# A change to a kernel

A Trainium2 kernel in raw Bass. Each change is traced through the code before it is run; then its result is given, and at the end why.

## The inputs

From the reference program:

~~~python
D_MODEL = 1024
BATCH = 1
SEQ = 256
DEPTH = 2
HEAD_DIM = 64
ROPE_THETA = 10000.0
RET_HEADS = 4
RET_DK = 64
RET_DV = 64
RET_CHUNK = 128
SWA_Q_HEADS = 6
SWA_KV_HEADS = 2
SWA_WINDOW = 128
SWA_BLOCK = 128
MLA_HEADS = 6
MLA_Q_RANK = 384
MLA_KV_RANK = 256
MLA_NOPE = 64
MLA_ROPE = 32
MLA_V = 64
MLA_BLOCK = 128
RET_W = RET_HEADS * RET_DV
SWA_W = SWA_Q_HEADS * HEAD_DIM
MLA_W = MLA_HEADS * MLA_V
D_MIX = RET_W + SWA_W + MLA_W
IN_SIZES = (
    RET_HEADS * RET_DK,
    RET_HEADS * RET_DK,
    RET_W,
    RET_W,
    SWA_Q_HEADS * HEAD_DIM,
    SWA_KV_HEADS * HEAD_DIM,
    SWA_KV_HEADS * HEAD_DIM,
    MLA_Q_RANK,
    MLA_KV_RANK,
    MLA_ROPE,
)
IN_COLS = sum(IN_SIZES)
N_EXPERTS = 16
N_GROUPS = 4
EXPERTS_PER_GROUP = N_EXPERTS // N_GROUPS
TOP_K = 2
D_EXPERT = 256
DEEPNORM_ALPHA = (2 * DEPTH) ** 0.25
DEEPNORM_BETA = (8 * DEPTH) ** -0.25
LN_EPS = 1e-5
RMS_EPS = 1e-6
NEG_INF = -1e30
N_HEADS = 8
N_KV_HEADS = 2
GQA_GROUP = N_HEADS // N_KV_HEADS
def setup_inputs(seed=0):
    out = dict(first_inputs(seed))
    for name, value in second_inputs(seed + 1).items():
        if name != "x":
            out[name + "_2"] = value
    return out
def setup_inputs(seed=0):
    import zlib
    import numpy as np
    out = dict(_drawn_inputs(seed))
    spreads = {}
    factors = {'ret_gn_w': 8.0,
     'swa_sinks': 8.0,
     'mla_q_norm_w': 5.607,
     'mla_kv_norm_w': 5.541,
     'b_gate_2': 8.0,
     'attn_sink_2': 23.925}
    for name, (base, spread) in spreads.items():
        noise = np.random.default_rng([zlib.crc32(name.encode()), seed]).standard_normal(out[name].shape)
        drawn = base * np.exp(spread * noise) if base else spread * noise
        out[name] = __import__('jax').numpy.asarray(drawn.astype(out[name].dtype))
    for name, factor in factors.items():
        out[name] = (out[name] * factor).astype(out[name].dtype)
    return out
~~~

## The kernel

This version passes the check below. Parts that the changes do not touch are left out, as marked.

~~~python
import numpy as np
import concourse.bass as bass
from concourse import mybir
from contextlib import ExitStack
F32 = mybir.dt.float32
F32R = mybir.dt.float32r
I32 = mybir.dt.int32
ACT = mybir.ActivationFunctionType
ALU = mybir.AluOpType
AX = mybir.AxisListType
P = 128
T = 256
NC = T // P
D = 1024
DK = D // P
DEPTH = 2
# ... lines 17 to 22 left out
KCAT = CQ
# ... lines 24 to 26 left out
MH, MD, MN, MR = 6, 96, 64, 32
NE, FE = 16, 256
# ... lines 29 to 31 left out
NU2 = 2816 // FE
POOLS = (2, 4, 8, 16)
GATES = (GB, GB + 512, GA, GA + 512)
RING = 3
SLAB = 2048
# ... lines 37 to 40 left out
MOE_RING, MOE_FIRST, MOE_OWN = 3 * RING + 5, 2, 2
# ... lines 42 to 50 left out
MOE_EARLY = MOE_OWN + MOE_FIRST
MOE_PLACES = [OWN_SLOT[s] if s < MOE_OWN else MOE_RING + s - MOE_OWN if s < MOE_EARLY else (s - MOE_EARLY) % MOE_RING for s in range(MOE)]
def moe_uses(slot):
    return MOE_PLACES.count(slot)
def moe_place(s):
    return MOE_PLACES[s], MOE_PLACES[:s].count(MOE_PLACES[s])
def first_use(slot):
# ... lines 58 to 63 stand in the diff
S2_OUT = S2_BR + 4
S2_FFN2 = S2_OUT + 4
S2 = S2_FFN2 + 3 * NU2
BASE2 = DEPTH * S1
assert S1 % RING == 0 and S2 % RING == 0
CONST = {}
def _constants():
    f = np.float32
    parts = []
# ... lines 73 to 76 left out
    def rotary(theta, d):
        inv = (f(theta) ** (-np.arange(0, d, 2, dtype=f) / f(d))).astype(f)
        ang = np.arange(T, dtype=f)[:, None] * inv[None]
        by_chunk = lambda t: t.reshape(NC, P, d // 2).transpose(1, 0, 2)
# ... lines 81 to 105 left out
    for w in POOLS:
        lo, hi = np.clip(t - w // 2, 0, T), np.clip(t + w // 2, 0, T)
# ... lines 108 to 123 left out
def job_table(jobs):
    at, count, release = {}, {}, []
    for n, (name, signal) in enumerate(jobs):
        at.setdefault(name, n)
        count[signal] = count.get(signal, 0) + 1
# ... lines 129 to 136 left out
class Signal:
    def __init__(self, sem, per_layer, first=0):
        self.sem, self.per_layer, self.first = sem, per_layer, first
    def after(self, l, n):
        return l * self.per_layer + (n + self.first)
def program(nc, a, out):
    ctx = ExitStack()
    with ctx:
        def sb(name, shape, dt=F32):
            return ctx.enter_context(nc.sbuf_tensor("sb_" + name, shape, dt))
        def signal(name, per_layer=0, first=0):
            return Signal(ctx.enter_context(nc.semaphore(name)), per_layer, first)
# ... lines 149 to 154 stand in the diff
        op_hi = sb("op_hi", [P, DK, T], F32R)
# ... lines 156 to 162 stand in the diff
        table = sb("table", [P, 2, D])
        rows_of = sb("rows_of", [COLS + 2 * DK * DEPTH, P])
        cols = sb("cols", [P, COLS])
# ... lines 166 to 178 left out
        with ExitStack() as turn:
            proj = turn.enter_context(nc.sbuf_tensor("sb_proj", [P, NC, IN2], F32))
            arena = turn.enter_context(nc.sbuf_tensor("sb_arena", [P, 11584], F32))
        unit_work = sb("unit_work", [P, 2 * NC * FE])
        xT = sb("xT", [P, DK, T])
        with ExitStack() as taken:
            xs_hi, xs_lo = (taken.enter_context(nc.sbuf_tensor("sb_" + name, [P, NC, DK, P], F32R)) for name in ("xs_hi", "xs_lo"))
        xT2, sums_of = sb("xT2", [P, DK, T]), sb("sums_of", [P, NC, D])
# ... lines 187 to 192 stand in the diff
        in_bank = lambda t: t.rearrange("p (c e n) -> p c e n", c=NC, e=8)
        by_expert = lambda t: t.rearrange("p (e c n) -> p c e n", c=NC, e=8)
        xg_flat = xg[:, :, :, :].rearrange("p h k n -> p (h k n)")
        moe = [None] * MOE_RING + [xg[:, 1, 4 * i:4 * i + 4, :].rearrange("p k n -> p (k n)") for i in range(MOE_FIRST)]
# ... lines 197 to 201 left out
        rw_tiles = rw[:, 0:DK * NE].rearrange("p (k n) -> p k n", k=DK)
# ... lines 203 to 210 left out
        ident = c("ident")
# ... lines 212 to 236 left out
        sg, av = (unit_work[:, o:o + NC * FE].rearrange("p (c n) -> p c n", c=NC) for o in (0, NC * FE))
# ... lines 238 to 249 left out
        def scratch():
            at = 0
# ... lines 252 to 268 left out
        order = take(32).rearrange("p (g n) -> p g n", g=8)
# ... lines 270 to 276 left out
        bank = [ctx.enter_context(nc.psum_tensor(f"bank{i}", [P, 512], F32)) for i in range(8)]
        TPB = 4
        HB, AB = 4, 6
        def first_up_bank(n0, ch):
            return bank[HB] if ch == 0 else bank[7] if n0 else bank[2]
        def by_quarter(ch, h, k):
            return bank[(6, 7, 0, 1)[2 * h + k // 2]][:, (k % 2) * P:(k % 2) * P + P]
        def ybank(ch, n):
            return bank[2 * ch + n]
# ... lines 286 to 289 left out
        x_in = [signal(f"x_in{ch}") for ch in range(NC)]
        ident_in, block_in, block2_in = signal("ident_in"), signal("block_in"), signal("block2_in")
        cols_in, small_in, set_up = signal("cols_in"), signal("small_in"), signal("set_up")
        stored = signal("stored")
        raw_in = [[signal(f"raw_in{i}_{half}") for half in range(2)] for i in range(RING)]
        hi_made, lo_made, slab_done = signal("hi_made"), signal("lo_made"), signal("slab_done")
        rw_summed, rw_total, rw_centred = signal("rw_summed"), signal("rw_total"), signal("rw_centred")
# ... lines 297 to 303 stand in the diff
            ("blk_c0", 5, 0), ("proj", 10, 0), ("ss_raw", 4, 0), ("ssq", 1, 0), ("rstd", 1, 0), ("latT", 3, 0),
            ("lat_hi", 3, 0), ("lat_lo", 3, 0), ("mla_q", 4, 0), ("mla_kv", 8, 0),
            ("sk2", 1, 0), ("mla_rot", 1, 0), ("ret_rot", 1, 0),
# ... lines 307 to 312 left out
            ("gathered", 2 * DK, 0), ("xg_a", 4, 0), ("xg_d", 12, 0), ("gates", 1, 0), ("slot", PAIRS, 0), ("of_slot", PAIRS, 0),
# ... lines 314 to 316 left out
        ):
            F[name] = signal("f_" + name, n, first)
        G = {}
        for name, n, first in (
            ("x_ready", 12, 2), ("cur", 1, 0), ("opT", 16, 0), ("op_hi", 16, 0), ("op_lo", 16, 0),
            ("ss", 3, 0), ("rstd", 3, 0), ("q_c0", 7, 0), ("proj", 6, 0), ("gate_in", 8, 0),
            ("gate", 4, 0), ("k_rot", 1, 0), ("rot", 1, 0), ("job", len(JOBS2), 0), ("copied", 13, 0),
            ("masked", 8, 0), ("mix_hi", 4, 0), ("mix_lo", 4, 0), ("negm", 2, 0), ("exped", 2, 0),
            ("probs", 2, 0), ("br_c0", 2, 0), ("z", 4, 0), ("br_out", 1, 0), ("out_c0", 2, 0),
# ... lines 326 to 331 stand in the diff
        final_scaled, final_a, final_d = signal("final_scaled"), signal("final_a"), signal("final_d")
        def slab_number(base, per_layer, l, j):
            return l * per_layer + (j + base)
        def halves(buffers, first, second):
            return [[t[:, o:o + n] for t in buffers] for o, n in ((0, first), (HALF, second))]
        def split_hi(act, raw_count, number, slot, first=HALF, second=HALF, parts=(0, 1)):
            for i, (r, h) in enumerate(halves((raw[slot], whi[slot]), first, second)):
                if i not in parts:
                    continue
                if i == 0:
                    act.wait_ge(slab_done.sem, number + 1)
                act.wait_ge(raw_in[slot][i].sem, raw_count)
                nc.scalar.activation(h, r, ACT.Copy).then_inc(hi_made.sem, 1)
        def split_lo(dve, number, slot, first=HALF, second=HALF, parts=(0, 1), on=nc.vector):
            for i, (r, h, o) in enumerate(halves((raw[slot], whi[slot], wlo[slot]), first, second)):
                if i not in parts:
                    continue
                dve.wait_ge(hi_made.sem, number * 2 + (i + 1))
                on.tensor_tensor(o, r, h.bitcast(F32), ALU.subtract).then_inc(lo_made.sem, 1)
        def products(ps, hi, lo, wh, wl, first, last):
            nc.tensor.matmul(ps, hi, wh, start=first, stop=False)
            nc.tensor.matmul(ps, hi, wl, start=False, stop=False)
            return nc.tensor.matmul(ps, lo, wh, start=False, stop=last)
        def moe_done(engine, l, s, layers_ago=0):
            done = F["done_b" if s % 2 else "done_a"]
# ... lines 357 to 366 left out
        def _(sp):
# ... lines 368 to 371 left out
            def load(number, slot, pieces, at_once=False):
                if at_once:
                    sp.wait_ge(lo_made.sem, number * 2 + 2)
                for i in (1, 0) if at_once else (0, 1):
                    if not at_once:
                        sp.wait_ge(lo_made.sem, number * 2 + (i + 1))
                    dst, src = pieces[i]
# ... lines 379 to 393 left out
            for l in range(DEPTH):
# ... lines 395 to 413 left out
                def expert_slab(s, free):
# ... lines 415 to 419 left out
                    slot = moe_place(s)[0]
                    dst = moe[slot][:, :]
                    if n < 4:
                        e, h = 2 * p + n % 2, n // 2
                        w = a["exp_w_gate_up"][bass.ds(l, 1), e:e + 1, 512 * h:512 * h + 512, :].rearrange("l e (p j) n -> p (l e j n)", j=4)
                    else:
# ... lines 426 to 432 stand in the diff
                    sp.wait_ge(F["x_ready"].sem, F["x_ready"].after(l, 0))
                    sp.dma_start(table[:, i, :], a[name][bass.ds(l, 1), :].to_broadcast([P, D])).then_inc(F["table"].sem, 16)
                for i in range(4):
                    put(S1_OUT + i, a["w_out"], 512 * (i // 2), 4, 512 * (i % 2), 512)
                expert_slab(first_use(BLOCK_SLOT), lambda: sp.wait_ge(F["weighted"].sem, F["weighted"].after(l, RH)))
                for i in range(RING):
                    number = slab_number(0, S1, l, S1 - RING + i)
                    expert_slab(first_use(RAW_SLOT[i]), lambda: sp.wait_ge(lo_made.sem, number * 2 + (2 + 2 * RING)))
                number = slab_number(0, S1, l, S1_OUT)
                for s in range(MOE_OWN, MOE_EARLY):
                    expert_slab(s, lambda: sp.wait_ge(slab_done.sem, number + (1 + RING)))
                expert_slab(first_use(TAIL_SLOT), lambda: None)
                for i in range(RING):
                    number = slab_number(0, S1, l, S1 - RING + i)
                    expert_slab(first_use(WHI_SLOT[i]), lambda: sp.wait_ge(slab_done.sem, number + (1 + RING)))
                    expert_slab(first_use(WLO_SLOT[i]), lambda: None)
                expert_slab(first_use(XT_SLOT), lambda: sp.wait_ge(F["logit"].sem, F["logit"].after(l, 8)))
                for i, name in enumerate(("ln2_g", "ln2_b")):
                    sp.wait_ge(F["ln1"].sem, F["ln1"].after(l, 4))
                    sp.dma_start(table[:, i, :], a[name][bass.ds(l, 1), :].to_broadcast([P, D])).then_inc(F["table"].sem, 16)
                for s in range(max(first_use(slot) for slot in range(MOE_RING - MOE_OWN)) + 1, MOE):
                    slot, use = moe_place(s)
                    before = [n for n in range(s) if moe_place(n) == (slot, use - 1)][0]
# ... lines 456 to 511 left out
        def _(pool):
# ... lines 513 to 552 left out
            for l in range(DEPTH):
# ... lines 554 to 565 left out
                for ch in range(NC):
# ... lines 567 to 572 left out
                    dst = proj[:, ch, KCAT:KCAT + 576].rearrange("p (h d) -> p h d", d=MD)[:, :, 64:96]
# ... lines 574 to 584 left out
                pool.wait_ge(F["ret_var"].sem, F["ret_var"].after(l, 1))
                nc.gpsimd.tensor_tensor(gn[:, 16:24], gn[:, 8:16], half[:, 0:8], ALU.pow).then_inc(F["ret_rstd"].sem, 1)
                for n in range(4):
                    if n == 1:
                        for h in range(2):
                            pool.wait_ge(F["xs_hi"].sem, F["xs_hi"].after(l, h + 1))
                            lo, hi = (t[:, 0, 4 * h:4 * h + 4, :] for t in (xs_lo, xs_hi))
                            v = x[:, 0, 512 * h:512 * h + 512].rearrange("p (q j) -> p j q", j=4)
                            nc.gpsimd.tensor_tensor(lo, v, hi.bitcast(F32), ALU.subtract).then_inc(F["xs_lo0"].sem, 1)
                    if n == 2:
                        moe_done(pool, l, last_use(WLO_SLOT[1]))
                        pool.wait_ge(lo_made.sem, 2 * RING + 2 * slab_number(0, S1, l + 1, 1) + 1)
                        split_lo(pool, slab_number(0, S1, l + 1, 1), 1, parts=(1,), on=nc.gpsimd)
                    pool.wait_ge(F["ln_var"].sem, F["ln_var"].after(l, n + 1))
                    nc.gpsimd.tensor_tensor(lrstd[:, n % 2:n % 2 + 1], lve[:, n % 2:n % 2 + 1], half[:, 0:1], ALU.pow).then_inc(F["ln_rstd"].sem, 1)
                moe_done(pool, l, last_use(BLOCK_SLOT))
                block = slice(COMMON, COMMON + PER_BLOCK) if l < DEPTH - 1 else slice(COMMON + PER_BLOCK, COMMON + 2 * PER_BLOCK)
                pool.dma_start(per_block[:], a["constants"][:, block]).then_inc(block_in.sem, 16)
            for ch in range(NC):
                pool.wait_ge(F["x_ready"].sem, F["x_ready"].after(DEPTH, 2 * ch - 2))
                pool.sem_inc(G["x_ready"].sem, 1)
            def rms(l, stage):
                pool.wait_ge(G["ss"].sem, G["ss"].after(l, stage + 1))
                nc.gpsimd.tensor_tensor(rms2, ss2, half[:, 0:2], ALU.pow).then_inc(G["rstd"].sem, 1)
            pool.wait_ge(first_ss.sem, 1)
# ... lines 610 to 618 stand in the diff
                for ch in range(NC):
                    qk = proj[:, ch, AQ:AQ + 640].rearrange("p (h d) -> p h d", d=HD)
                    tabs = [t[:, ch:ch + 1, :].to_broadcast([P, 10, 8]) for t in cs]
                    tmp = [t[:, 0:80].rearrange("p (h d) -> p h d", d=8) for t in (rot3, rot4)]
                    rotate(qk[:, :, 0:8], qk[:, :, 8:16], *tabs, *tmp)
                    src = proj[:, ch, AK:AK + 128].rearrange("p (g d) -> p g d", g=AG)
                    for e in range(2):
                        nc.gpsimd.tensor_copy(ak2[:, ch, :, e, :], src)
# ... lines 627 to 632 stand in the diff
        @block.tensor
        def _(pe):
            pe.wait_ge(ident_in.sem, 16)
            def wait(S, name, l, n):
                pe.wait_ge(S[name].sem, S[name].after(l, n))
            def slab_ready(number):
                pe.wait_ge(lo_made.sem, number * 2 + 2 * (1 + RING))
            def tile(slot, n, half, k, c0, width):
                o = (k * n if k < half else HALF + (k - half) * n) + c0
                return whi[slot][:, o:o + width], wlo[slot][:, o:o + width]
            def tile_pair(slot, k):
                return (t[slot][:, :].rearrange("p (i k n) -> p i k n", i=2, n=FE)[:, :, k, :] for t in (whi, wlo))
            def slab(number, slot, n, tiles, dst, opening, closing, c0_signal=None, hi=op_hi, lo=op_lo, before=None, paired=False, first_half=False):
                if not first_half:
                    slab_ready(number)
                for ch in range(NC):
                    for k, t in enumerate(tiles):
# ... lines 650 to 653 left out
                        if first_half and ch == 0 and k == 1:
                            pe.wait_ge(lo_made.sem, number * 2 + (1 + 2 * RING))
                        if first_half and ch == 0 and k == len(tiles) // 2:
                            slab_ready(number)
                        tok = slice(ch * P, ch * P + P)
# ... lines 659 to 674 left out
            def slabs_by_chunk(number, slot, dst, c0_signal, before, paired, hi_ready=None):
                for ch in range(NC):
                    for s in range(2):
                        at = (slot + s) % RING
# ... lines 679 to 690 left out
                        for k in range(4):
                            t = 4 * s + k
                            before(ch, t)
                            tok = slice(ch * P, ch * P + P)
                            w = tile_pair(at, k) if paired else tile(at, 512, 2, k, 0, 512)
                            i = products(dst(ch), op_hi[:, t, tok], op_lo[:, t, tok], *w, t == 0, t == DK - 1)
                        if ch == 1:
                            i.then_inc(slab_done.sem, 1)
                    if ch == 0:
                        i.then_inc(c0_signal.sem, 1)
            def unit_up(number, slot, h_signal, before, paired, to=lambda ch: bank[HB + ch][:, :], between=None):
                slab(number, slot, 512, range(0, 4), to, True, False, before=before, paired=paired)
# ... lines 703 to 716 stand in the diff
                    if final and between is not None:
# ... lines 718 to 756 stand in the diff
                def take(self):
                    n, self.n = self.n, self.n + 1
                    if n >= 4:
                        name, count = self.release[n - 4]
                        wait(self.S, name, self.l, count)
                    return bank[4 + n % 4]
                def done(self, i):
# ... lines 764 to 773 left out
            for l in range(DEPTH):
                jobs = Jobs(F, l, RELEASE1)
                num = lambda j: slab_number(0, S1, l, j)
                def x_transposed(ch, halves_of=range(2)):
                    def ready(h):
                        if l > 0:
                            wait(F, "x_ready", l, 2 * ch + h - 3)
                        elif h == 0:
                            pe.wait_ge(x_in[ch].sem, 16)
                    transposes_c(F, ch, ready, halves_of=halves_of)
                def x_ready(*turns):
                    def before(ch, t):
# ... lines 786 to 791 left out
                def block1(b, j, before=None, halves=range(2), first_half=False):
                    n = BLOCKS1[b][1]
                    at = 2 * (b % 2)
# ... lines 795 to 947 left out
                for ch in range(NC):
                    for nh in range(2):
# ... lines 950 to 955 left out
                        for k in range(4):
                            tok = slice(ch * P, ch * P + P)
# ... lines 958 to 984 left out
                before, ones = c("before"), c("ones")
                both = hot.rearrange("p c e -> p (c e)")
                nc.tensor.matmul(b[:, 0:NC * NE], before, both, start=True, stop=True).then_inc(F["ranked"].sem, 1)
# ... lines 988 to 992 left out
                def gather(half, k, b, ch):
                    to = in_slot[:, ch, 8 * half:8 * half + 8, :].rearrange("p e n -> p (e n)")
# ... lines 995 to 997 left out
                def early_gather():
# ... lines 999 to 1005 left out
                    wait(F, "xs_lo", l, 2)
                    for k, (name, n) in zip(range(4, DK), (("xg_a", 1), ("xg_d", 1), ("xg_a", 2), ("xg_a", 3))):
                        wait(F, name, l, n)
# ... lines 1009 to 1017 stand in the diff
                def pair_up(p):
                    if p:
                        wait(F, "aT_out", l, p)
                    if p == 4:
                        wait(F, "xg_d", l, 12)
                    for h in range(2):
                        w = expert_slabs(up_slab(p, h))
                        for k in range(4):
# ... lines 1026 to 1029 left out
                            for e, r in enumerate(streams):
# ... lines 1031 to 1033 left out
                                if k == 3:
                                    i.then_inc(F[done[e]].sem, 1)
                def pair_slots(p):
# ... lines 1037 to 1043 left out
                    for ch, r in enumerate(streams):
                        to = in_slot[:, ch, 2 * p:2 * p + 2, :].rearrange("p e n -> p (e n)").bitcast(F32)
                        i = nc.tensor.matmul(bank[5][r, 0:P + NE], to, pick[:, ch, :], start=True, stop=True)
                    i.then_inc(F["slot"].sem, 1)
# ... lines 1048 to 1061 left out
                    i.then_inc(F["aT"].sem, 1)
# ... lines 1063 to 1102 left out
                    i.then_inc(F["aT"].sem, 1)
# ... lines 1104 to 1157 left out
                    pe.sem_inc(F["slot"].sem, PAIRS)
# ... lines 1159 to 1165 left out
            for l in range(DEPTH):
# ... lines 1167 to 1297 left out
                for i in range(4):
                    h, nh = i // 2, i % 2
                    hi, lo = ((lat_hi, lat_lo), (op_hi, op_lo))[h]
# ... lines 1301 to 1312 left out
        def _(act):
            def wait(S, name, l, n):
                act.wait_ge(S[name].sem, S[name].after(l, n))
            def hi1(l, j, parts=(0, 1)):
                n = l * S1 + j
                split_hi(act, count1(l, j), n, j % RING, *WIDTH1.get(j, WHOLE), parts=parts)
            def hi2(l, j):
                split_hi(act, count2(l, j), slab_number(BASE2, S2, l, j), j % RING)
# ... lines 1321 to 1329 stand in the diff
                            wait(S, "h_c0", l, u + (n0 + 1))
                        else:
# ... lines 1332 to 1355 stand in the diff
            def operand_hi_c(S, l, n0, banks, order=((0, 0), (0, 1), (1, 0), (1, 1)), hi=op_hi):
                for n, (ch, h) in enumerate(order):
                    wait(S, "opT", l, n0 + n + 1)
                    nc.scalar.activation(hi[:, 4 * h:4 * h + 4, ch * P:ch * P + P], bank[banks + 2 * ch + h][:, :].rearrange("p (k t) -> p k t", k=4),
                                         ACT.Copy).then_inc(S["op_hi"].sem, 1)
            for l in range(DEPTH):
                def block_out(b, j):
                    c0, n = BLOCKS1[b]
                    at = 2 * (b % 2)
                    for ch in range(NC):
                        if ch == 0:
                            wait(F, "blk_c0", l, b + 1)
                        else:
                            act.wait_ge(slab_done.sem, slab_number(0, S1, l, j + 1) + 1 + RING)
                        nc.scalar.activation(proj[:, ch, c0:c0 + n], bank[at + ch][:, 0:n], ACT.Copy).then_inc(F["proj"].sem, 1)
                def copies(dst, n0, count0):
                    for n, (d, rows, width) in enumerate(dst):
                        wait(F, "job", l, n0 + n + 1)
                        nc.scalar.activation(d, bank[4 + (n0 + n) % 4][0:rows, 0:width], ACT.Copy).then_inc(F["copied"].sem, 1)
# ... lines 1375 to 1422 left out
                    i.then_inc(F["lat_hi"].sem, 1)
# ... lines 1424 to 1575 left out
                        i.then_inc(G["op_hi"].sem, 1)
# ... lines 1577 to 1588 left out
                        i.then_inc(G["op_hi"].sem, 1)
# ... lines 1590 to 1681 left out
            def square(part, ch, o, n, to):
                act.wait_ge(G["x_ready"].sem, G["x_ready"].after(DEPTH - 1, 8 + part))
                act.drain()
                nc.scalar.activation(proj[:, ch, GA + o:GA + o + n], x[:, ch, o:o + n], ACT.Square, accum_out=ss_raw2[:, to:to + 1]).then_inc(G["ss_raw"].sem, 1)
# ... lines 1686 to 1688 left out
            for ch, nh in ((0, 0), (1, 1)):
# ... lines 1690 to 1692 left out
                nc.scalar.activation(v, v, ACT.Copy, scale=rms2[:, ch:ch + 1]).then_inc(final_a.sem, 1)
        @block.vector
        def _(dve):
            tt, ts, stt = nc.vector.tensor_tensor, nc.vector.tensor_scalar, nc.vector.scalar_tensor_tensor
            def wait(S, name, l, n):
                dve.wait_ge(S[name].sem, S[name].after(l, n))
            def lo1(l, j, parts=(0, 1)):
                split_lo(dve, l * S1 + j, j % RING, *WIDTH1.get(j, WHOLE), parts=parts)
            def lo2(l, j):
                split_lo(dve, slab_number(BASE2, S2, l, j), j % RING)
            def slab_is_done(number):
                dve.wait_ge(slab_done.sem, number + 1 + RING)
            def units_lo(S, l, base, per_layer, j0, count, n0, col):
                def ahead(j_fixed, u, parts=(0, 1)):
                    split_lo(dve, l * per_layer + u * 3 + (base + j_fixed), j_fixed % RING, parts=parts)
                def activations(u, chunks=range(NC), of=lambda ch: bank[HB + ch]):
                    for ch in chunks:
# ... lines 1710 to 1734 stand in the diff
                    wait(S, "op_hi", l, n0 + n + 1)
                    part = (slice(None), slice(4 * h, 4 * h + 4), slice(ch * P, ch * P + P))
                    tt(lo[part], bank[banks + 2 * ch + h][:, :].rearrange("p (k t) -> p k t", k=4), hi[part].bitcast(F32),
                       ALU.subtract).then_inc(S["op_lo"].sem, 1)
            def scaled_lo(ch, halves_of=range(2)):
                for h in halves_of:
                    dve.wait_ge(part_hi.sem, 2 * ch + h + 1)
                    for k in range(4):
                        if k == 2:
                            dve.wait_ge(G["op_hi"].sem, G["op_hi"].after(0, 2 * ch + h + 1))
                        t, tok = 4 * h + k, slice(ch * P, ch * P + P)
# ... lines 1746 to 1749 left out
                    i.then_inc(G["op_lo"].sem, 1)
            def row_max(dst, src):
                nc.vector.tensor_reduce(dst, src, axis=AX.X, op=ALU.max, negate=True)
            def layer_columns(l, vectors, cur, row):
                at = 0
                for _, n in vectors:
                    i = nc.vector.tensor_copy(cur[:, at:at + n], cols[:, bass.ds(l * n + row, n)])
                    at, row = at + n, row + DEPTH * n
# ... lines 1758 to 1799 left out
                    i.then_inc(F["lat_lo"].sem, 1)
# ... lines 1801 to 2057 left out
                        i.then_inc(G["op_lo"].sem, 1)
# ... lines 2059 to 2265 left out
~~~

## The check

Each version is built for the chip and then run in the instruction-level simulator with its race detector on. The run must end, and the outputs must be finite and agree with the reference within bounds. A version can fail by a data race, a semaphore race, a deadlock, NaN or inf, wrong values, a read of memory that it has not written, or a refusal by the build. The simulator fills memory that was never written with NaN and refuses most reads of bytes that still belong to an earlier tile. The race detector takes semaphore waits and drains, with what follows from them, as order. Queue order serves between TensorE's matmuls and transposes, except in the row-tile case below; on another engine it does not order a compute instruction's write after an earlier compute instruction's read, whatever the distance. It also counts as data races, when nothing orders them, two engines on one PSUM bank and 32-partition quadrant, reads included; two matmuls from different row tiles of one tiling mode into one bank and quadrant; and two Pool instructions in which different Q7 cores both read or both write the same 16 partitions, the cores being counted from each operand's start partition. A wait on an engine's compute instruction covers its earlier compute instructions. Most reads of SBUF or PSUM bytes last written under another tensor's name are refused, padding included.

## Change 1, to the kernel above

~~~diff
--- before.py
+++ after.py
@@ -58,6 +58,11 @@
     return MOE_PLACES.index(slot)
 def last_use(slot):
     return MOE - 1 - MOE_PLACES[::-1].index(slot)
+NS = NU2 - 1
+A21, A11, A12, A22, S1_OF_A, S2_OF_A, S3_OF_A, S4_OF_A = range(8)
+T2_OF_B, T3_OF_B, T1_OF_B, T4_OF_B = range(4)
+FAST = {1: (A11, (0, 0), None, 3), 2: (A12, (1, 0), None, 0), 3: (S4_OF_A, (1, 1), None, 1), 4: (A22, None, T4_OF_B, 2),
+        5: (S1_OF_A, None, T1_OF_B, 7), 6: (S2_OF_A, None, T2_OF_B, 5), 7: (S3_OF_A, None, T3_OF_B, 6)}
 S2_Q = 3 * NU2
 S2_KV, S2_P, S2_GATE = S2_Q + 2, S2_Q + 3, S2_Q + 5
 S2_BR = S2_GATE + 8
@@ -149,6 +154,7 @@
         with ExitStack() as dense:
             ring = lambda name, dt: [dense.enter_context(nc.sbuf_tensor(f"sb_{name}{i}", [P, SLAB], dt)) for i in range(RING)]
             raw, whi, wlo = ring("raw", F32), ring("whi", F32R), ring("wlo", F32R)
+            t_hi, t_lo = (dense.enter_context(nc.sbuf_tensor(f"sb_{name}", [P, 4, 512], F32R)) for name in ("t_hi", "t_lo"))
         slabs = [sb(f"moe{i}", [P, SLAB]) for i in range(3 * RING)]
         own = [sb(f"own{i}", [P, SLAB]) for i in range(MOE_OWN)]
         x = sb("x", [P, NC, D])
@@ -156,7 +162,6 @@
         op_lo = sb("op_lo", [P, DK, T], F32R)
         lat_hi = sb("lat_hi", [P, 5, T], F32R)
         lat_lo = sb("lat_lo", [P, 5, T], F32R)
-        act_hi, act_lo = lat_hi[:, 0:2, :], lat_lo[:, 0:2, :]
         last_hi, last_lo = lat_hi[:, 2:4, :], lat_lo[:, 2:4, :]
         const = sb("const", [P, COMMON])
         per_block = sb("per_block", [P, PER_BLOCK])
@@ -187,6 +192,11 @@
         in_slot = sb("in_slot", [P, NC, NE, SEATS], F32R)
         y_hi, y_lo = (t[:, :, :].rearrange("p (b k) t -> p b (k t)", b=2) for t in (op_hi, op_lo))
         pair_y = [tuple(y[:, p % 2, :] for y in (y_hi, y_lo)) for p in range(PAIRS)]
+        with ExitStack() as fast:
+            t_raw = fast.enter_context(nc.sbuf_tensor("sb_t_raw", [P, 4, 512], F32))
+            a_parts = fast.enter_context(nc.sbuf_tensor("sb_a_parts", [P, 8, P], F32))
+            mix_a_hi, mix_a_lo = (fast.enter_context(nc.sbuf_tensor(f"sb_{name}", [P, 7, P], F32R)) for name in ("mix_a_hi", "mix_a_lo"))
+            joint = fast.enter_context(nc.sbuf_tensor("sb_joint", [P, 3, 512], F32))
         xg = sb("xg", [P, 2, DK, 8 * CAP])
         tail = sb("tail", [P, SLAB])
         of_slot = [lat_hi[:, p, 0:P] if p < 5 else lat_lo[:, p - 5, 0:P] for p in range(PAIRS)]
@@ -297,7 +307,7 @@
         first_hi, first_lo = signal("first_hi"), signal("first_lo")
         part_hi, part_lo = signal("part_hi"), signal("part_lo")
         first_ss, first_rstd = signal("first_ss"), signal("first_rstd")
-        moe_in = [signal(f"moe_in{i}", 16 * moe_uses(i)) for i in range(MOE_RING + MOE_FIRST)]
+        moe_in = [signal(f"moe_in{i}", 32 * moe_uses(i)) for i in range(0, MOE_RING + MOE_FIRST, 2)]
         F = {}
         for name, n, first in (
             ("x_ready", 4, 2), ("cols", 1, 0), ("cur", 1, 0), ("opT", 8, 0), ("op_hi", 4, 0), ("op_lo", 4, 0),
@@ -326,6 +336,7 @@
             ("bgate", 16, 0), ("poolw", 16, 0), ("ss_raw", 6, 0),
             ("h_c0", 2 * NU2, 0), ("sg", 4 * NU2, 0), ("a", 4 * NU2, 0),
             ("aT", 2 * NU2, 0), ("a_hi", 2 * NU2, 0), ("a_lo", 2 * NU2, 0), ("y_part", 6, 0),
+            ("direct_hi", 2 * NS, 0), ("t_made", 2 * NS, 0), ("a_in", 2 * NS, 0), ("s_made", 2 * NS, 0),
         ):
             G[name] = signal("g_" + name, n, first)
         final_ss, final_rstd = signal("final_ss"), signal("final_rstd")
@@ -426,7 +437,7 @@
                         e = 2 * (p - 1) + n % 2
                         w = a["exp_w_down"][bass.ds(l, 1), e:e + 1, :, :].rearrange("l e (p j) n -> p (l e j n)", j=2)
                     free()
-                    sp.dma_start(dst, w).then_inc(moe_in[slot].sem, 16)
+                    sp.dma_start(dst, w).then_inc(moe_in[slot // 2].sem, 16)
                 for s in range(MOE_OWN):
                     expert_slab(s, lambda: moe_done(sp, l, last_use(OWN_SLOT[s]), 1))
                 for i, name in enumerate(("ln1_g", "ln1_b")):
@@ -610,9 +621,27 @@
             nc.gpsimd.tensor_tensor(rms2[:, 0:1], ss2[:, 0:1], half[:, 0:1], ALU.pow).then_inc(first_rstd.sem, 1)
             pool.wait_ge(G["ss"].sem, G["ss"].after(0, 1))
             nc.gpsimd.tensor_tensor(rms2[:, 1:2], ss2[:, 1:2], half[:, 0:1], ALU.pow).then_inc(G["rstd"].sem, 1)
+            def weight_sums(l, j0, run):
+                slot = (j0 + 4) % RING
+                b11, b12, b21, b22 = (raw[slot][:, o:o + 512] for o in range(0, SLAB, 512))
+                t1, t2, t3, t4 = (t_raw[:, i, :] for i in (T1_OF_B, T2_OF_B, T3_OF_B, T4_OF_B))
+                tt = nc.gpsimd.tensor_tensor
+                def unit(u):
+                    for i in range(2):
+                        pool.wait_ge(raw_in[slot][i].sem, l * (16 * S2 // RING) + u * 16 + 16 * ((BASE2 + j0 + 4) // RING + 1))
+                    pool.wait_ge(lo_made.sem, slab_number(BASE2, S2, l, u * 3 + (j0 + 1)) * 2 + 2 + 2 * RING)
+                    tt(t1, b12, b11, ALU.subtract)
+                    tt(t3, b22, b12, ALU.subtract)
+                    pool.drain()
+                    tt(t2, b22, t1, ALU.subtract)
+                    pool.drain()
+                    tt(t4, b21, t2, ALU.subtract).then_inc(G["t_made"].sem, 1)
+                with pool.Fori(0, NS) as u:
+                    unit(u)
             for l in range(DEPTH):
                 if l > 0:
                     rms(l, 0)
+                weight_sums(l, 0, 0)
                 rms(l, 1)
                 pool.wait_ge(G["proj"].sem, G["proj"].after(l, 4))
                 cs = [c(n + "_r16").rearrange("p (c d) -> p c d", c=NC) for n in ("cos", "sin")]
@@ -627,6 +656,7 @@
                 pool.drain()
                 pool.sem_inc(G["rot"].sem, 1)
                 rms(l, 2)
+                weight_sums(l, S2_FFN2, 1)
             for ch in range(NC):
                 pool.wait_ge(final_ss.sem, ch + 1)
                 nc.gpsimd.tensor_tensor(rms2[:, ch:ch + 1], ss2[:, ch:ch + 1], half[:, 0:1], ALU.pow).then_inc(final_rstd.sem, 1)
@@ -703,14 +733,28 @@
                 if between is not None:
                     between()
                 slab(number + 1, (slot + 1) % RING, 512, range(4, 8), to, False, True, h_signal, before=before, paired=paired)
-            def unit_transposes(S, l, before, n):
-                pe.wait_ge(S["a"].sem, S["a"].after(l, 2 * n))
-                for f in range(2):
-                    for ch in range(NC):
-                        i = nc.tensor.transpose(bank[AB][:, f * T + ch * P:f * T + ch * P + P], av[:, ch, f * P:f * P + P], ident)
-                i.then_inc(S["aT"].sem, 1)
-            def unit_down(S, l, number, slot, n, parts, closing=False, hi=act_hi, lo=act_lo, ends=None, done=True, between=None, opening=False):
-                pe.wait_ge(S["a_lo"].sem, S["a_lo"].after(l, n))
+            def unit_transposes(S, l, n, to, order):
+                wait(S, "a", l, 2 * n)
+                for i, (ch, f) in enumerate(order):
+                    t = nc.tensor.transpose(to[:, i * P:i * P + P], av[:, ch, f * P:f * P + P], ident)
+                t.then_inc(S["aT"].sem, 1)
+            def up_by_chunk(S, l, number, slot, u, n0, banks, ready, between):
+                for ch in range(NC):
+                    ready(ch)
+                    for s in range(2):
+                        at = (slot + s) % RING
+                        if ch == 0:
+                            slab_ready(number + s)
+                        for k in range(4):
+                            t, tok = 4 * s + k, slice(ch * P, ch * P + P)
+                            i = products(banks(ch)[:, :], op_hi[:, t, tok], op_lo[:, t, tok], *tile_pair(at, k), t == 0, t == DK - 1)
+                        if ch == 1:
+                            i.then_inc(slab_done.sem, 1)
+                    if ch == 0:
+                        i.then_inc(S["h_c0"].sem, 1)
+                        between()
+            def last_down(S, l, number, slot, n, parts, between):
+                wait(S, "a_lo", l, n)
                 slab_ready(number)
                 for m, (ch, nh) in enumerate(parts):
                     final = m == len(parts) - 1
@@ -718,39 +762,73 @@
                         between()
                     for k in range(2):
                         tok = slice(ch * P, ch * P + P)
-                        i = products(ybank(ch, nh)[:, :], hi[:, k, tok], lo[:, k, tok],
-                                     *tile(slot, D, 1, k, 512 * nh, 512), opening and k == 0, closing and k == 1)
-                    if ends is not None and not final:
-                        i.then_inc(ends.sem, 1)
-                if done:
-                    i.then_inc(slab_done.sem, 1)
+                        i = products(ybank(ch, nh)[:, :], last_hi[:, k, tok], last_lo[:, k, tok],
+                                     *tile(slot, D, 1, k, 512 * nh, 512), (ch, nh) == (1, 1) and k == 0, k == 1)
+                    if not final:
+                        i.then_inc(S["y_part"].sem, 1)
+                i.then_inc(slab_done.sem, 1)
+            def fast_down(slot, names, opening=False, closing=False):
+                for name in names:
+                    of_a, direct, of_b, b = FAST[name]
+                    w = tile(slot, D, 1, direct[0], 512 * direct[1], 512) if direct else (t_hi[:, of_b, :], t_lo[:, of_b, :])
+                    i = products(bank[b][:, :], mix_a_hi[:, of_a - 1, :], mix_a_lo[:, of_a - 1, :], *w, opening, closing)
+                return i
             def open_residual(ch, halves_of=range(2)):
                 for nh in halves_of:
                     nc.tensor.matmul(ybank(ch, nh)[:, :], c("alpha"), x[:, ch, 512 * nh:512 * nh + 512], start=True, stop=False)
             by_chunk, by_half = ((0, 0), (0, 1), (1, 0), (1, 1)), ((0, 0), (1, 0), (0, 1), (1, 1))
             def units(S, l, base, per_layer, j0, count, n0, before, parts, between=None, paired=True):
                 num = lambda j: slab_number(base, per_layer, l, j)
+                run = n0 // NU2
+                mixed, plain = ((1, 0), (0, 0), (0, 1), (1, 1)), ((0, 0), (1, 0), (0, 1), (1, 1))
+                up_slot, down_slot = (j0 + 2) % RING, (j0 + 4) % RING
                 first_up = lambda ch: first_up_bank(n0, ch)[:, :]
                 if l == 0 and j0 == 0:
                     slabs_by_chunk(num(0), 0, first_up, S["h_c0"], before, paired)
                 else:
                     unit_up(num(j0), j0 % RING, S["h_c0"], before, paired, to=first_up)
-                wait(S, "a", l, 2 * n0 + 1)
-                unit_up(num(j0 + 2), (j0 + 2) % RING, S["h_c0"], None, paired,
-                        between=lambda: unit_transposes(S, l, 0, n0 + 1))
-                unit_down(S, l, num(j0 + 4), (j0 + 4) % RING, n0 + 1, by_chunk, opening=True)
-                unit_transposes(S, l, 0, n0 + 2)
+                def a_ready(u):
+                    wait(S, "a_lo", l, u + n0)
+                def second_ready(ch):
+                    if ch == 0:
+                        wait(S, "a", l, 2 * n0 + 1)
+                up_by_chunk(S, l, num(j0 + 2), up_slot, 1, n0, lambda ch: bank[HB + ch], second_ready,
+                            lambda: unit_transposes(S, l, n0 + 1, first_up_bank(n0, 1), mixed))
+                a_ready(1)
+                fast_down(down_slot, (1, 2, 3), True)
+                slab_ready(num(j0 + 4))
+                fast_down(down_slot, (5,), True)
+                unit_transposes(S, l, n0 + 2, bank[HB], mixed)
+                fast_down(down_slot, (4, 6, 7), True).then_inc(slab_done.sem, 1)
+                def up_ready(u):
+                    def ready(ch):
+                        if ch == 0:
+                            wait(S, "a_in", l, u + run * NS)
+                        else:
+                            wait(S, "a", l, u * 2 + (2 * n0 + 1))
+                    return ready
                 with pe.Fori(2, count - 1) as u:
+                    def first_part():
+                        a_ready(u)
+                        fast_down(down_slot, (1, 2, 3))
                     j = u * 3 + (j0 - 1)
-                    unit_up(num(j), (j0 + 2) % RING, S["h_c0"], None, paired)
-                    unit_down(S, l, num(j + 2), (j0 + 4) % RING, u + n0, by_chunk)
-                    unit_transposes(S, l, 0, u + (n0 + 1))
-                j = j0 + 3 * count - 4
-                unit_up(num(j), (j0 + 2) % RING, S["h_c0"], None, paired)
-                unit_down(S, l, num(j + 2), (j0 + 4) % RING, n0 + count - 1, by_chunk[0:2], done=False)
-                unit_transposes(S, l, 0, n0 + count)
-                unit_down(S, l, num(j + 2), (j0 + 4) % RING, n0 + count - 1, by_chunk[2:4])
-                unit_down(S, l, num(j + 3), (j0 + 5) % RING, n0 + count, parts, True, last_hi, last_lo, S["y_part"], between=between)
+                    up_by_chunk(S, l, num(j), up_slot, u, n0, lambda ch: bank[HB], up_ready(u), first_part)
+                    slab_ready(num(j + 2))
+                    fast_down(down_slot, (4, 5))
+                    unit_transposes(S, l, u + (n0 + 1), bank[HB], mixed)
+                    fast_down(down_slot, (6, 7)).then_inc(slab_done.sem, 1)
+                u = count - 1
+                j = j0 + 3 * u - 1
+                def last_parts():
+                    a_ready(u)
+                    slab_ready(num(j + 2))
+                    fast_down(down_slot, (1, 6, 7), closing=True)
+                up_by_chunk(S, l, num(j), up_slot, u, n0, lambda ch: bank[HB], up_ready(u), last_parts)
+                fast_down(down_slot, (5,), closing=True)
+                fast_down(down_slot, (2,))
+                unit_transposes(S, l, n0 + count, bank[HB], plain)
+                fast_down(down_slot, (3, 4)).then_inc(slab_done.sem, 1)
+                last_down(S, l, num(j + 3), (j0 + 5) % RING, n0 + count, parts, between)
             class Jobs:
                 def __init__(self, S, l, release):
                     self.S, self.l, self.release, self.n = S, l, release, 0
@@ -1009,9 +1087,9 @@
                         gather(0, k, gather_bank(k), 0)
                         gather(0, k, gather_bank(k), 1).then_inc(F["gathered"].sem, 1)
                 def expert_slabs(s):
-                    for n in (s, s + 1):
-                        slot, use = moe_place(n)
-                        pe.wait_ge(moe_in[slot].sem, moe_in[slot].after(l, 16 * (use + 1)))
+                    slot, use = moe_place(s)
+                    assert moe_place(s + 1) == (slot + 1, use) and slot % 2 == 0
+                    pe.wait_ge(moe_in[slot // 2].sem, moe_in[slot // 2].after(l, 32 * (use + 1)))
                     return [moe[moe_place(n)[0]] for n in (s, s + 1)]
                 streams = (slice(0, CAP), slice(CAP, P))
                 done = ("done_a", "done_b")
@@ -1321,9 +1399,9 @@
             def units_hi(S, l, base, per_layer, j0, count, n0, col, more=True, second=lambda: None):
                 num = lambda j: slab_number(base, per_layer, l, j)
                 ring = per_layer // RING
-                def ahead(j_fixed, u):
+                def ahead(j_fixed, u, parts=(0, 1)):
                     split_hi(act, l * (16 * ring) + u * 16 + 16 * (base // RING + j_fixed // RING + 1),
-                             l * per_layer + u * 3 + (base + j_fixed), j_fixed % RING)
+                             l * per_layer + u * 3 + (base + j_fixed), j_fixed % RING, parts=parts)
                 def silu(u, last_slab, chunks=range(NC), of=lambda ch: bank[HB + ch]):
                     for ch in chunks:
                         if ch == 0:
@@ -1332,24 +1410,58 @@
                             act.wait_ge(slab_done.sem, last_slab + 1 + RING)
                         nc.scalar.activation(sg[:, ch, :], of(ch)[:, 0:FE], ACT.Silu,
                                              scale=1.0 if col is None else col(ch)).then_inc(S["sg"].sem, 1)
+                run = n0 // NU2
+                slot = (j0 + 4) % RING
+                def direct_hi(u):
+                    for i, part in enumerate((slice(0, 512), slice(D, 2 * D))):
+                        act.wait_ge(raw_in[slot][i].sem, l * (16 * ring) + u * 16 + 16 * (base // RING + (j0 + 4) // RING + 1))
+                        last = nc.scalar.activation(whi[slot][:, part], raw[slot][:, part], ACT.Copy)
+                    last.then_inc(S["direct_hi"].sem, 1)
+                def t_part(part):
+                    nc.scalar.activation(t_hi[:, 2 * part:2 * part + 2, :], t_raw[:, 2 * part:2 * part + 2, :], ACT.Copy).then_inc(hi_made.sem, 1)
+                def operands_hi(u):
+                    act.wait_ge(slab_done.sem, num(u * 3 + (j0 + 4)) + 1)
+                    wait(S, "t_made", l, u + (run * NS + 1))
+                    t_part(0)
+                    wait(S, "s_made", l, u + (run * NS + 1))
+                    nc.scalar.activation(mix_a_hi[:, :, :], a_parts[:, A11:S4_OF_A + 1, :], ACT.Copy).then_inc(S["a_hi"].sem, 1)
+                    t_part(1)
+                def turned_in(u, b):
+                    wait(S, "aT", l, u + (n0 + 1))
+                    nc.scalar.activation(a_parts[:, 0:4, :].rearrange("p i t -> p (i t)"), b[:, :], ACT.Copy).then_inc(S["a_in"].sem, 1)
+                one = lambda ch: bank[HB]
                 silu(0, num(j0 + 1), (0,))
                 ahead(j0 + 3, 0)
                 second()
                 silu(0, num(j0 + 1), (1,), lambda ch: first_up_bank(n0, ch))
-                ahead(j0 + 4, 0)
-                def hi_part(n, to=act_hi):
-                    wait(S, "aT", l, n)
-                    nc.scalar.activation(to.rearrange("p f t -> p (f t)"), bank[AB][:, :], ACT.Copy).then_inc(S["a_hi"].sem, 1)
-                def unit(u):
-                    hi_part(u + n0)
+                act.wait_ge(slab_done.sem, num(j0 + 4) + 1)
+                direct_hi(0)
+                silu(1, num(j0 + 3), (0,))
+                turned_in(0, first_up_bank(n0, 1))
+                operands_hi(0)
+                ahead(j0 + 2, 1, (0,))
+                silu(1, num(j0 + 3), (1,))
+                ahead(j0 + 2, 1, (1,))
+                ahead(j0 + 3, 1)
+                turned_in(1, bank[HB])
+                act.wait_ge(slab_done.sem, num(j0 + 4) + 1 + RING)
+                direct_hi(1)
+                with act.Fori(2, count - 1) as u:
+                    operands_hi(u - 1)
+                    silu(u, num(u * 3 + j0), (0,), one)
+                    act.wait_ge(slab_done.sem, num(u * 3 + (j0 - 1)) + 1 + RING)
+                    direct_hi(u)
                     ahead(j0 + 2, u)
-                    silu(u, num(u * 3 + j0))
-                with act.Fori(1, count - 1) as u:
-                    unit(u)
+                    silu(u, num(u * 3 + j0), (1,), one)
                     ahead(j0 + 3, u)
-                    ahead(j0 + 4, u)
-                unit(count - 1)
-                hi_part(n0 + count, last_hi)
+                    turned_in(u, bank[HB])
+                u = count - 1
+                operands_hi(u - 1)
+                silu(u, num(u * 3 + j0), (0,), one)
+                ahead(j0 + 2, u)
+                silu(u, num(u * 3 + j0), (1,), one)
+                wait(S, "aT", l, n0 + count)
+                nc.scalar.activation(last_hi.rearrange("p f t -> p (f t)"), bank[HB][:, :], ACT.Copy).then_inc(S["a_hi"].sem, 1)
                 if more:
                     ahead(j0 + 3, count - 1)
                     ahead(j0 + 4, count - 1)
@@ -1710,25 +1822,82 @@
                         wait(S, "sg", l, u * 2 + (2 * n0 + ch + 1))
                         stt(out=av[:, ch, :], in0=of(ch)[:, FE:2 * FE], scalar=col(u, ch), in1=sg[:, ch, :],
                             op0=ALU.mult, op1=ALU.mult).then_inc(S["a"].sem, 1)
-                def lo_part(n, to=act_lo, hi=act_hi):
-                    wait(S, "a_hi", l, n)
-                    tt(to.rearrange("p f t -> p (f t)"), bank[AB][:, :],
-                       hi.rearrange("p f t -> p (f t)").bitcast(F32), ALU.subtract).then_inc(S["a_lo"].sem, 1)
+                run = n0 // NU2
+                slot = (j0 + 4) % RING
+                number = lambda u: slab_number(base, per_layer, l, u * 3 + (j0 + 4))
+                def direct_lo(u):
+                    wait(S, "direct_hi", l, u + (run * NS + 1))
+                    for part in (slice(0, 512), slice(D, 2 * D)):
+                        tt(wlo[slot][:, part], raw[slot][:, part], whi[slot][:, part].bitcast(F32), ALU.subtract)
+                def t_part(u, part):
+                    two = slice(2 * part, 2 * part + 2)
+                    dve.wait_ge(hi_made.sem, number(u) * 2 + (part + 1))
+                    tt(t_lo[:, two, :], t_raw[:, two, :], t_hi[:, two, :].bitcast(F32), ALU.subtract).then_inc(lo_made.sem, 1)
+                def sums_of_a(u):
+                    wait(S, "a_in", l, u + (run * NS + 1))
+                    of = lambda i: a_parts[:, i, :]
+                    tt(of(S1_OF_A), of(A21), of(A22), ALU.add)
+                    tt(of(S3_OF_A), of(A11), of(A21), ALU.subtract)
+                    dve.drain()
+                    tt(of(S2_OF_A), of(S1_OF_A), of(A11), ALU.subtract)
+                    dve.drain()
+                    tt(of(S4_OF_A), of(A12), of(S2_OF_A), ALU.subtract).then_inc(S["s_made"].sem, 1)
+                def operands_lo(u):
+                    t_part(u, 0)
+                    wait(S, "a_hi", l, u + (n0 + 1))
+                    tt(mix_a_lo[:, :, :], a_parts[:, A11:S4_OF_A + 1, :], mix_a_hi[:, :, :].bitcast(F32), ALU.subtract).then_inc(S["a_lo"].sem, 1)
+                    t_part(u, 1)
+                one = lambda ch: bank[HB]
                 activations(0, (0,))
                 ahead(j0 + 3, 0, (0,))
                 activations(0, (1,), lambda ch: first_up_bank(n0, ch))
                 ahead(j0 + 3, 0, (1,))
-                ahead(j0 + 4, 0)
-                def unit(u):
-                    lo_part(u + n0)
+                direct_lo(0)
+                wait(S, "aT", l, n0 + 1)
+                activations(1, (0,))
+                sums_of_a(0)
+                operands_lo(0)
+                activations(1, (1,))
+                ahead(j0 + 2, 1)
+                ahead(j0 + 3, 1, (0,))
+                sums_of_a(1)
+                ahead(j0 + 3, 1, (1,))
+                direct_lo(1)
+                with dve.Fori(2, count - 1) as u:
+                    operands_lo(u - 1)
+                    activations(u, (0,), one)
+                    direct_lo(u)
                     ahead(j0 + 2, u)
-                    activations(u)
-                with dve.Fori(1, count - 1) as u:
-                    unit(u)
+                    activations(u, (1,), one)
                     ahead(j0 + 3, u)
-                    ahead(j0 + 4, u)
-                unit(count - 1)
-                lo_part(n0 + count, last_lo, last_hi)
+                    sums_of_a(u)
+                def halved(ch, nh, y):
+                    v = x[:, ch, 512 * nh:512 * nh + 512]
+                    return stt(out=v, in0=y, scalar=0.5, in1=v, op0=ALU.mult, op1=ALU.add)
+                u = count - 1
+                operands_lo(u - 1)
+                activations(u, (0,), one)
+                slab_is_done(number(u - 1) - 2)
+                p1, u2, u3 = (joint[:, i, :] for i in range(3))
+                nc.vector.tensor_copy(p1, bank[3][:, :])
+                dve.drain()
+                tt(u2, bank[5][:, :], p1, ALU.add)
+                halved(0, 0, p1)
+                dve.drain()
+                tt(u3, bank[6][:, :], u2, ALU.add)
+                halved(0, 1, u2)
+                dve.drain()
+                halved(1, 0, u3)
+                halved(1, 1, u3)
+                ahead(j0 + 2, u)
+                activations(u, (1,), one)
+                wait(S, "a_hi", l, n0 + count)
+                tt(last_lo.rearrange("p f t -> p (f t)"), bank[HB][:, :],
+                   last_hi.rearrange("p f t -> p (f t)").bitcast(F32), ALU.subtract).then_inc(S["a_lo"].sem, 1)
+                slab_is_done(number(u - 1))
+                halved(0, 1, bank[7][:, :])
+                halved(1, 1, bank[7][:, :])
+                dve.drain()
                 return lambda j_fixed: ahead(j_fixed, count - 1)
             def operand_lo_c(S, l, n0, banks, order=((0, 0), (0, 1), (1, 0), (1, 1)), hi=op_hi, lo=op_lo):
                 for n, (ch, h) in enumerate(order):
~~~

### Trace

1. Hunks in order.
 - Constants: `NS = NU2 - 1` = 10, block names, the `FAST` table (operands and bank of seven products).
 - `t_hi`, `t_lo` (2048 fp32 each) join the `dense` stack; `act_hi/act_lo` go.
 - The `fast` stack: `t_raw` 2048, `a_parts` 1024, `mix_a_*` 896 each, `joint` 1536 fp32, released before `xg`.
 - `moe_in`: one semaphore per slot pair, 32 per use; SP and PE follow.
 - Four `G` signals: `direct_hi`, `t_made`, `a_in`, `s_made`.
 - Pool: `weight_sums` loops.
 - PE: `up_by_chunk`, `fast_down`, `last_down`, new `units`.
 - ACT and DVE: new unit schedules; DVE adds partial results into `x`.

2. Space. Nine ring tensors precede `t_hi/t_lo`, and nine `moe` slabs precede the two `own` slabs, all 8 KiB, so `t_hi/t_lo` fall on `own`. The `fast` total is 2048+1024+1792+1536 = 6400 fp32. With `CAP` = 64 (`streams` split P at CAP, and a 2048-wide slab is four k of `8 * CAP`), `xg` is 8192 fp32. No growth follows.

3. Could Pool overwrite `xg` while the last expert matmuls read it? Before `weight_sums(0, 0, 0)` Pool waits on `first_ss` and on `G["ss"].after(0, 1)`, sums of the x that layer 1's experts produce. Those reads are over. `t_hi` is written later still, after `t_made`. Whether left-out lines use `xg_flat` in the second half is not printed.

4. `moe_in` pairs. Can 32 be reached by two loads of one slot? Within a layer a slot's next load waits for the previous slab's `moe_done`, at a layer's first use it follows through earlier waits, and PE used that slab only after 32 for both. Exact. The assertion about even, adjacent slots: s=2,3 give 14,15; s=4 gives 0, s=5 gives 1, and so on. For s=0,1 it depends on `OWN_SLOT`, left out.

5. Algebra. A order `mixed` = (1,0),(0,0),(0,1),(1,1) gives A21, A11, A12, A22 in `a_parts` 0..3, as named. S1=A21+A22, S2=S1−A11, S3=A11−A21, S4=A12−S2. T1=B12−B11, T2=B22−T1, T3=B22−B12, and T4 is stored as B21−T2, the negated form.
 Bank 3=A11·B11, 0=A12·B21, 1=S4·B22, 2=A22·T4, 7=S1·T1, 5=S2·T2, 6=S3·T3. DVE forms p1=bank3, u2=bank5+p1, u3=bank6+u2.
 C11=bank0+p1; C12=bank1+u2+bank7; C21=bank2+u3, the sign right through negated T4; C22=u3+bank7. Every `halved` call matches, (1,1) taking the final unit in a reopened bank 3. `of_a - 1` maps 1..7 to mix 0..6.

6. Slab counters, j0=0, base aside. Downs are slabs 4,7,...,31; up pairs are (0,1),(2,3),(5,6),...,(29,30); the last down is 32. ACT `hi_made` order: 3 by `ahead(j0+3,0)`, 4 by two `t_part`s, 5, 6, then at u=2: 7, 8, 9. DVE `lo_made`: 3, 4, 5, 6, 7, 8, 9, two each. Last: 31, then 32 at u=10, then 33 and 34 by the remaining `ahead`s. `a_in` counts 0..9, so 10 = NS per run, and unit 10 waits for 10.

7. Can PE use P1 to P3 before `wlo` is ready, as `first_part` has no `slab_ready`? It waits `a_lo` ≥ u+n0, from `operands_lo(u-1)`, which DVE issues after `direct_lo(u-1)`; a wait covers earlier instructions. Conversely, `direct_hi(u)` overwrites those parts after slab 3u−1 is done, an increment in ch 1, after `first_part` in ch 0. Products 4 to 7 read `t_*`. In the prelude `direct_hi(1)` waits for slab 4 itself.

8. `t_hi` reuse: at u=5 `operands_hi(4)` waits `num(16)+1`, meaning slab 13, the previous down, is done; this also protects `mix_a_hi`. `t_raw` reuse: Pool unit 4 waits for `lo_made` of slab 13, the previous unit's t parts. `raw` reuse: SP reloads after `t_part(·,0)` lo, which follows `direct_lo`, and through `hi_made` and `t_made` follows Pool and ACT. Pool's dependent subtractions have drains between, and all start at partition 0.

9. `a_parts`: `turned_in(u)` waits `aT`, whose transposes wait both `a` of unit u, the second of which DVE issues after `operands_lo(u-1)`; so old reads are over. `sums_of_a(u)` follows through `a_in`, and drains separate S1, S2 and S4. `av` chunk 0 is rewritten only after `sums_of_a(u-1)`, hence after `aT`; the prelude has an explicit `aT` wait.

10. PSUM. The Trainium skill's PSUM page makes any two engines on one bank and quadrant a collision, reads included. Bank 4 serves ch 0, ch 1 and the transposes in turn: ch 0 waits `a_in` of u−1, ch 1 waits the first `a` of u (after both silu and product), transposes wait the second. Run 0 unit 0 uses bank 2 and its transposes go there; P4 opens bank 2 after `a_lo`, so ACT's copy is over. Run 1 uses bank 7 the same way, P5 opening after `a_lo`. Unit 1's bank 5 is reopened by P6 after the transposes' wait for all of unit 1's `a`. Each group opens once in its own bank, so the `first_mm` clearing rule harms no neighbour.

11. End of a run. DVE waits `number(9)-2` = 29, incremented in ch 1 after `last_parts` closed banks 3, 6 and 5. `last_down` reopens bank 3 after `a_lo` 11, which DVE raises after reading it. Bank 7 is read after slab 31, which follows P5. `x` parts (0,1) and (1,1) are updated twice: the first has a drain after it, and the second is covered through `a` → `aT` → `a_hi`. `dve.drain()` ends the block before later readers of `x`.

12. Deadlock, loop u=2. PE ch 0 needs `a_in` 2 and slabs 5, 6: all from the prelude. `first_part` needs `operands_*(1)`: slab 4 done, `t_made` 2, `s_made` 2, none waiting on unit 2. ACT `direct_hi(2)` needs raw slab 10, loaded after lo of 7, and slab 5 done, which needs only DVE's first activation. Silu ch 1 needs slab 6, then PE's transposes need the second `a`. No cycle. Prelude: `ahead(j0+2,1,(0,))` needs slab 2 done, in ch 1 after unit 0's transposes; nothing later on ACT feeds it. Pool's loop precedes `rms(l,1)`, which is needed only after the run.

13. Operands: Pool touches SBUF only; each DVE instruction has at most one PSUM input; the new F32R tiles are written by ACT or DVE as F32R. The B12 quarter of `whi/wlo` is not written for a down slab that `fast_down` uses, and not read by `fast_down`. Semaphores: sixteen `moe_in` become eight and four are added.

14. No fault is found in the printed lines. The riskiest access is `direct_hi(u)` rewriting weights still in use one unit back, closed by `act.wait_ge(slab_done.sem, num(u * 3 + (j0 - 1)) + 1 + RING)` after `first_part`. Remaining doubt lies in left-out lines: `OWN_SLOT` and uses of `xg_flat`. The forecast is a pass.

Verdict before the run: it passes the check (chance of passing: 77 in 100).

### Result

The version passed the check. It also gave the right result on a Trainium2 chip.

## Why change 1 passed

A near version failed with a data race:

~~~text
RaceCondition: Single-core race (core 0)
WRITE(sb_unit_work) without proper synchronization with prior op READ(sb_unit_work) which is PE instruction #2201, but this WRITE is only synchronized with PE instructions through #2199.
Prior Instruction I-3985 :  PE Matmult out=[dt.float32@bank2_set+128:[[512, 128], [1, 128]]] in=[dt.float32@sb_const_set:[[1312, 128], [1, 128]], dt.float32@sb_unit_work_set+512:[[1024, 128], [1, 128]]] start_tensor_calc=True stop_tensor_calc=True is_transpose=True tile_size=(128, 128) tile_position=(0, 0) 
[cut]
~~~

From that version to this one:

~~~diff
--- before.py
+++ after.py
@@ -768,9 +768,9 @@
                         i.then_inc(S["y_part"].sem, 1)
                 i.then_inc(slab_done.sem, 1)
-            def fast_down(slot, names, opening=False):
+            def fast_down(slot, names, opening=False, closing=False):
                 for name in names:
                     of_a, direct, of_b, b = FAST[name]
                     w = tile(slot, D, 1, direct[0], 512 * direct[1], 512) if direct else (t_hi[:, of_b, :], t_lo[:, of_b, :])
-                    i = products(bank[b][:, :], mix_a_hi[:, of_a - 1, :], mix_a_lo[:, of_a - 1, :], *w, opening, False)
+                    i = products(bank[b][:, :], mix_a_hi[:, of_a - 1, :], mix_a_lo[:, of_a - 1, :], *w, opening, closing)
                 return i
             def open_residual(ch, halves_of=range(2)):
@@ -823,7 +823,8 @@
                     a_ready(u)
                     slab_ready(num(j + 2))
-                    fast_down(down_slot, (1, 6, 7))
+                    fast_down(down_slot, (1, 6, 7), closing=True)
                 up_by_chunk(S, l, num(j), up_slot, u, n0, lambda ch: bank[HB], up_ready(u), last_parts)
-                fast_down(down_slot, (5, 2))
+                fast_down(down_slot, (5,), closing=True)
+                fast_down(down_slot, (2,))
                 unit_transposes(S, l, n0 + count, bank[HB], plain)
                 fast_down(down_slot, (3, 4)).then_inc(slab_done.sem, 1)
@@ -1853,4 +1854,5 @@
                 ahead(j0 + 3, 0, (1,))
                 direct_lo(0)
+                wait(S, "aT", l, n0 + 1)
                 activations(1, (0,))
                 sums_of_a(0)
~~~

The place that breaks most easily is `av` in `unit_work` between units 0 and 1. PE transposes unit 0's `av` into `first_up_bank(n0, 1)`, which is bank 2 in the first run, inside `up_by_chunk` for unit 1. It does so in `between()`, right after the chunk-0 product that raises `h_c0`. That increment is what lets ACT's silu and then DVE's `activations(1, (0,))` go on, and it covers only PE instructions up to itself. The transposes come after it, so nothing else orders DVE's rewrite of `av` chunk 0 after their reads.

`wait(S, "aT", l, n0 + 1)` closes this, since `aT` is raised by the last of the four transposes. In the loop the wait is not needed: `operands_lo(u - 1)` waits on `a_hi`, which ACT raises after `a_in` and so after `aT`. In the prelude `operands_lo(0)` comes after `activations(1, (0,))`.

The near version lacks that wait. Its message names a write of `sb_unit_work` against a PE transpose reading `sb_unit_work_set+512` into `bank2_set+128`, synchronised only through PE #2199, with the read at #2201. That is the second transpose, (0,0), at column 128, two instructions past the covered one; the writer is likely `activations(1, (0,))`. The `closing` edits are not involved in this race.

The trace in hindsight. Step 9 decided it, with "the prelude has an explicit `aT` wait"; step 14 ranked another access, `direct_hi(u)`, as riskiest and did not single this one out. Step 6's counts stand: slab 7's parts come from `operands_hi(1)`, which is in trip u=2, and slabs 8 and 9 follow there. Steps 2, 3 and 4 rested partly on left-out lines (`CAP`, uses of `xg_flat`, `OWN_SLOT`); the pass settles these for the simulator only on the paths that it ran, and the chip run gave the right result.

To carry over. When a software pipeline moves a consumer's read behind the signal that releases the next producer, check the prelude separately: a wait that orders buffer reuse in the loop may come too late in the first trips.
